# A change to a kernel

A Trainium2 kernel in raw Bass for eight cores. Each change is traced through the code before it is run; then its result is given, and at the end why.

## The inputs

From the reference program:

~~~python
D_MODEL = 1024
BATCH = 1
SEQ = 512
DEPTH = 1
GDN_HEADS = 4
GDN_DK = 64
GDN_DV = 64
GDN_CONV = 4
GDN_CHUNK = 64
MOBA_HEADS = 4
MOBA_HD = 64
MOBA_BLOCK = 256
MOBA_TOPK = 3
MOBA_QCHUNK = 32
MLA_HEADS = 4
MLA_Q_LORA = 192
MLA_KV_LORA = 128
MLA_NOPE = 64
MLA_ROPE = 32
MLA_V = 64
MLA_QBLOCK = 128
ROPE_THETA = 10000.0
S5_GROUP = 16
S5_GROUPS = 16
S5_WIDTH = S5_GROUP * S5_GROUPS
S5_STATE = 64
D_FF = 2816
FFN_CONV = 3
EPS = 1e-6
GDN_W = GDN_HEADS * GDN_DV
MOBA_W = MOBA_HEADS * MOBA_HD
MLA_W = MLA_HEADS * MLA_V
D_MIX = GDN_W + MOBA_W + MLA_W + S5_WIDTH
SPLITS = (GDN_HEADS * GDN_DK, GDN_HEADS * GDN_DK, GDN_W, GDN_W, GDN_HEADS, GDN_HEADS,
          MOBA_W, MOBA_W, MOBA_W,
          MLA_Q_LORA, MLA_KV_LORA, MLA_ROPE,
          S5_WIDTH)
N_IN = sum(SPLITS)
kernel_name = 'hymba_style_hybrid_trunk'
~~~

The reference program's inputs, by name, type and shape, before any split over the cores:

~~~text
x: float32 [1, 512, 1024]
norm1_g: float32 [1, 1024]
w_in: float32 [1, 1024, 2408]
gdn_conv_w: float32 [1, 4, 768]
gdn_a_log: float32 [1, 4]
gdn_dt_bias: float32 [1, 4]
gdn_norm_g: float32 [1, 64]
mla_q_norm_g: float32 [1, 192]
mla_w_uq: float32 [1, 192, 384]
mla_kv_norm_g: float32 [1, 128]
mla_w_ukv: float32 [1, 128, 512]
s5_lam_re: float32 [1, 16, 64]
s5_lam_im: float32 [1, 16, 64]
s5_b_re: float32 [1, 16, 64, 16]
s5_b_im: float32 [1, 16, 64, 16]
s5_c_re: float32 [1, 16, 16, 64]
s5_c_im: float32 [1, 16, 16, 64]
s5_d: float32 [1, 16, 16]
s5_log_dt: float32 [1, 16]
s5_glu_w: float32 [1, 256, 256]
s5_glu_b: float32 [1, 256]
w_out: float32 [1, 1024, 1024]
norm2_g: float32 [1, 1024]
ffn_w_up: float32 [1, 1024, 5632]
ffn_conv_w: float32 [1, 3, 5632]
ffn_w_down: float32 [1, 2816, 1024]
final_norm_g: float32 [1024]
~~~

## The kernel

This version passes the check below. Parts that the changes do not touch are left out, as marked.

~~~python
import math
from contextlib import ExitStack
import numpy as np
import concourse.bass as bass
from concourse import mybir
F32 = mybir.dt.float32
BF16 = mybir.dt.bfloat16
ALU = mybir.AluOpType
ACT = mybir.ActivationFunctionType
AX = mybir.AxisListType
CORES = 8
RING = 3
STRIP = 64
P = 128
L = 512
OWN = L // CORES
HALO = 2
WIN = OWN + HALO
W0 = L - WIN
PAD = WIN
D = 1024
KD = D // P
H = 4
HD = 64
PAIRS = H // 2
CH = 64
NCH = L // CH
QC = 2
QT = QC * CH
CONV = 4
QW = QT + CONV
LEVELS = 6
QLORA, KVLORA, ROPE, MLA_QK = 192, 128, 32, 96
G, GW, NS = 16, 16, 64
ST = G * NS // P
PROBS = 3
BLK = 4
DFF = 2816
JF = DFF // P
UPG = JF // 2
EPS = 1e-6
BIG = 1e30
ROUND = 1.5 * 2.0 ** 23
TWO_PI = (6.28125, 1.9350051879882812e-3, 3.0199159819567529e-7)
A_Q, A_K, A_V, A_Z, A_A, A_B, M_Q, M_K, M_V, C_Q, C_KV, C_KR, S_U = (
    0, 256, 512, 768, 1024, 1028, 1032, 1288, 1544, 1800, 1992, 2120, 2152)
MIX_ORDER = [0, 1, 6, 7, 2, 3, 4, 5]
WEAVE = """
m1.0.1 bt gkk.1 lt0 m2.0.1 lt1 uA:4 gkq.1 uA m1.0.2 lt2 gv.1 lt3 krope.0 uB:2 m2.0.2 uB:2 m1.1.0 uB:2
m1.0.3 uB:2 m1.1.1 z.0 su m2.0.3 m2.1.1 z.1 cq m1.0.4 horner.0 mk0:1 m1.1.2 mk0:2 m2.0.4 mk0:1 m2.1.2 mk0:1
m1.0.5 mk0:1 m1.1.3 mk0:2 m2.0.5 css m2.1.3 bu.0 yt.0 kvss m1.1.4 bu.1 zm:1 guw.0 zm:1 m2.1.4 zm:1 gpt.0 zm m1.1.5 scan.0 rec.0.0 mk1:2
m2.1.5 scan.1 rec.0.1 mk1:1 yt.1 scan.2 mk1:1 rec.0.2 mk1:1 cqn.0 guw.1 rec.0.3 mk1:1 rec.0.4 mk1:2 rec.0.5 mlaq gpt.1 y.0 rec.0.6 gelu.0 mlak0 rec.1.0
mlak1 rec.1.1 kcopy.0 glu.0 glu.1 mlavA gws.0 rec.1.2 mlavB gfin.0 rec.1.3 gout.0 score.0 rec.1.4 gfac.0
score.1 rec.1.5 gouT.0 score.2 diag.0 rec.1.6 out.2 gws.1 out.3 gfin.1 gout.1 gfac.1
pt.0 diag.1 score.3 out.0 pt.1 pv.0 gouT.1 diag.2 score.4 out.1 pt.2 pv.1 diag.3 score.5
pt.3 pv.2 diag.4 score.6 out.4 pt.4 pv.3 diag.5 score.7 out.5
pt.5 pv.4 diag.6 pt.6 pv.5 diag.7 pt.7 pv.6 out.6 pv.7 out.7
"""
CONSTS = [("ident", P), ("zeros", HALO), ("istack", CH), ("blockones", P), ("dmask", CH), ("level", LEVELS * CH),
# ... lines 60 to 65 left out
CONST_COLS = _at
VECS = [("n1", KD), ("n2", KD), ("conv", CONV * 6), ("qn", 2), ("kvn", 1), ("glub", 2), ("sd", 2), ("gn", 1), ("lre", ST),
# ... lines 68 to 72 left out
VEC_COLS = _at
UNIT = 4 * D
IN_UNITS = 6
U_TOK, U_LATE = 2, 5
U_OUT0 = IN_UNITS
U_FFN0 = U_OUT0 + 2
DPU = 4
DOWNS = -(-JF // DPU)
FFN_ORDER = [("up", 0), ("up", 1)]
for _n in range(DOWNS):
    FFN_ORDER += [("up", _g) for _g in (2 * _n + 2, 2 * _n + 3) if _g < UPG] + [("down", _n)]
UNITS = U_FFN0 + len(FFN_ORDER)
WARM = 3
UPW = 96
WIDE, WIDE_GROUPS = 1, 8
WUQ, WUKV, WGLU = 2 * D, 3 * D, 3 * D + 512
def constants(core):
    c = np.zeros((P, CONST_COLS), np.float32)
    def put(name, a):
        c[:a.shape[0], CO[name]:CO[name] + a.shape[1]] = a
# ... lines 93 to 115 left out
    put("ropec", np.tile(np.concatenate([cos, cos]), (4, 1)))
    put("ropes", np.tile(np.concatenate([-sin, sin]), (4, 1)))
# ... lines 118 to 122 left out
def vectors(a):
    v = np.zeros((P, VEC_COLS), np.float32)
    def put(name, arr, row=0, col=0):
        v[row:row + arr.shape[0], VO[name] + col:VO[name] + col + arr.shape[1]] = arr
# ... lines 127 to 134 left out
    put("gn", np.tile(a["gdn_norm_g"][0][:, None], (2, 1)))
# ... lines 136 to 152 left out
    def cols(at, n, width=P):
        t = np.zeros((KD, P, width), np.float32)
        t[:, :, :n] = w_in[:, at:at + n].reshape(KD, P, n)
        return t.transpose(1, 0, 2).reshape(P, KD * width)
    misc = np.zeros((KD, P, P), np.float32)
    for at, col, n in ((0, C_KR, 32), (32, C_KR + 16, 16), (48, C_KR, 16), (64, A_A, 4), (96, A_B, 4)):
        misc[:, :, at:at + n] = w_in[:, col:col + n].reshape(KD, P, n)
    misc = misc.transpose(1, 0, 2).reshape(P, D)
# ... lines 161 to 174 left out
    glu = a["s5_glu_w"][0].reshape(2, P, 256).transpose(1, 0, 2).reshape(P, 512)
# ... lines 176 to 187 left out
_INS = ["x", "norm1_g", "w_in", "gdn_conv_w", "gdn_a_log", "gdn_dt_bias", "gdn_norm_g", "mla_q_norm_g",
# ... lines 189 to 191 left out
def hybrid_core(nc, a):
    ctx = ExitStack()
    with ctx:
        def sb(name, shape, dt=F32):
            return ctx.enter_context(nc.sbuf_tensor(name, shape, dt))
        def sem(name):
            return ctx.enter_context(nc.semaphore(name))
        def sems(name):
            return [sem(f"{name}{p}") for p in range(PAIRS)]
# ... lines 201 to 203 left out
        spare = sb("spare", [P, UNIT])
        hT = sb("hT", [P, KD, PAD + L])
        rstd = sb("rstd", [P, L])
# ... lines 207 to 211 left out
        misc = sb("misc", [P, L])
        rows = sb("rows", [P, L])
# ... lines 214 to 220 left out
        GDN = 4 * 2 * L + 3 * L + 2 * 2 * QT
        expg = [sb(f"expg{p}", [P, QT]) for p in range(PAIRS)]
        glast = [sb(f"glast{p}", [P, NCH]) for p in range(PAIRS)]
        onorm = [sb(f"onorm{p}", [P, 2, QC]) for p in range(PAIRS)]
# ... lines 225 to 237 left out
        BC = 2 * ST * 2 * GW
# ... lines 239 to 253 left out
        arena = sb("arena", [P, PAIRS * GDN + S5T + 4 * ST * WIN])
        gdn = [arena[:, GDN * p:GDN * p + GDN] for p in range(PAIRS)]
# ... lines 256 to 261 left out
        g_all = gkv[:].rearrange("p j t -> p (j t)")[:, 0:JF * OWN].rearrange("p (j t) -> p j t", j=JF)
        rstd_row = gate[:, 0, :]
        def frame(k, first=0, n=L):
            return hT[:, k, PAD + first:PAD + first + n]
        blocks_of, stack_of = [], []
        for p in range(PAIRS):
            at, b, s = 0, {}, {}
            for n in ("KN", "LT", "KW", "KD"):
                b[n] = gdn[p][:, at:at + 2 * L].rearrange("p (c a i) -> p c a i", c=NCH, a=2)
                at += 2 * L
            for n in ("QD", "ATT"):
                b[n] = gdn[p][:, at:at + 2 * QT].rearrange("p (c a i) -> p c a i", c=QC, a=2)
                at += 2 * QT
            BLOCKED = at
            for n in ("DT", "M1", "U"):
                s[n] = gdn[p][:, at:at + L].rearrange("p (c i) -> p c i", c=NCH)
                at += L
            b["Y"] = b["V"] = b["KN"]
            b["W"] = b["LT"]
            s["X"] = s["DT"]
# ... lines 282 to 292 left out
        tmp = s5buf[:, S5T:S5T + 4 * ST * WIN]
        prod = tmp.rearrange("p (m s t) -> p m s t", m=4, s=ST)
        zprod = tmp[:, 0:4 * L].rearrange("p (m s b c) -> p m s b c", m=4, s=ST // 2, b=BLK)
        rotated = s5buf[:, 0:2 * ST * WIN].rearrange("p (r n) -> p r n", r=2)
        apart = s5buf[:, 2 * ST * WIN:3 * ST * WIN].rearrange("p (f m t) -> p f m t", f=2, m=4)
        rot4 = rotated.rearrange("p r (s t) -> p r s t", s=ST)
        late = spare[:]
        k96 = late[0:MLA_QK, 0:H * L].rearrange("p (h t) -> p h t", h=H)
        mlav = late[:, H * L:H * L + D].rearrange("p (b n) -> p b n", b=BLK)
        prob = [late[0:WIN, H * L + D + L * b:H * L + D + L * b + L] for b in range(PROBS - 1)] + [rows[0:WIN, :]]
        ropet = utok[:].rearrange("p b n -> p (b n)").rearrange("p (m t) -> p m t", m=2)
        x2T = utok[:].rearrange("p b n -> p (b n)")[:, 0:KD * WIN].rearrange("p (k t) -> p k t", k=KD)
        junk = mov[:].rearrange("p b n -> p (b n)")
        x2_squares = junk[:, 0:KD * WIN].rearrange("p (k t) -> p k t", k=KD)
        gain = rstd
        swapped = mix[0:32].rearrange("p k t -> p (k t)")[:, 0:L]
        y_sb = gkv[:].rearrange("p j t -> p (j t)")[:, JF * OWN:JF * OWN + L]
        slots = [[ring[:, r, :]] for r in range(RING)] + [[hT[:].rearrange("p k t -> p (k t)")[:, 0:UNIT]], [rot[:], s5w[:, 0:2 * D]]]
        slots += [[arena[:, UNIT * n:UNIT * n + UNIT]] for n in range(4)] + [[spare[:]]]
        S_FRAME, S_S5, S_GDN, S_S5BUF, S_SPARE = RING, RING + 1, RING + 2, RING + 5, RING + 6
        FFN_SLOTS = [S_FRAME, S_S5, S_S5BUF, U_LATE % RING, S_GDN, S_GDN + 1, S_GDN + 2, U_OUT0 % RING, S_SPARE,
                     (U_OUT0 + 1) % RING]
        ps = ctx.enter_context(nc.psum_tensor("ps", [P, 8 * L], F32))
        def bank(b, n=L, at=0):
            return ps[:, b * L + at:b * L + at + n]
        both_parts = ps[:, 4 * L:8 * L].rearrange("p (h q c a i) -> p h q c a i", h=2, q=PAIRS, c=NCH // 2, a=2)
        beta_k = utok[:].rearrange("p b n -> p (b n)").rearrange("p (c a i) -> p c a i", c=NCH, a=2)
        YT = ps[0:CH, 2 * L:4 * L].rearrange("p (c n) -> p c n", c=NCH)
        WB = ps[:, 2 * L:4 * L]
# ... lines 322 to 330 left out
        cleared, identity_set, blocks_clear, pad_clear, masks16 = (sem(n) for n in (
            "constants_set", "identity_set", "blocks_cleared", "pad_cleared", "bf16_masks_ready"))
# ... lines 333 to 338 left out
        pre_ps, pre_act, pre_dve, late_ps, late_act, late_dve = (sems(n) for n in (
            "operands_in_psum", "operands_by_scalar", "operands_by_vector", "outputs_in_psum", "outputs_by_scalar",
            "outputs_by_vector"))
        K_NORMED, DECAY_ARG, BETA_K, LT_DONE, KW_KD_DONE, ATT_DONE, BETA_V = range(1, 8)
        K_SUMS, GAMMA, BETA, KK, KQ, V_TOKENS = range(1, 7)
        K_SQUARES, K_FACTOR, G_LAST, G_EXP, K_HALF, K_BLOCKS, DECAY = range(1, 8)
        U_W, W_T, TRANSITIONS, W_STATE, O_PS, O_T = range(1, 7)
        U_DONE, W_DONE, WT_DONE, PT_DONE, O_SQUARES, O_FACTOR = range(1, 7)
        V_NEW, O_SUMS, O_HALF, O_NORMED, MIXED = range(1, 6)
        GATE_LOGS, GAMMAS, LAST_LESS_GAMMA, BETA_DECAY = range(1, 5)
        qd_ready, vbd_ready, m1_ps, m1_ready, x_ready, yt_ps, invT_ready, m2_ps, kv_ps, state_ready = (sems(n) for n in (
            "qd_blocks", "v_blocks", "m1_ps", "m1_ready", "inverse", "inverse_transposed", "inverse_blocks", "m2_ps",
            "state_ps", "state_ready"))
# ... lines 352 to 359 left out
        (cq_fac, kv_fac, cq_ready, kv_ready, q_copied, krot, kcopy) = (
            sem(n) for n in ("cq_factor", "ckv_factor", "cq_normed", "ckv_normed", "mla_q_copied", "rope_key",
                             "rope_key_copied"))
        sc_ps, sc_max, p_exp, diag_ready, pT_ps, pT_ready, pv_done, attmix = (sem(n) for n in (
            "scores", "scores_max", "prob_exp", "norm_diagonal", "prob_transposed", "probT_ready", "pv_done",
            "attention_mixed"))
# ... lines 366 to 371 left out
        def C(name, w=None, lo=0, hi=P, off=0):
            return const[lo:hi, CO[name] + off:CO[name] + off + (w or dict(CONSTS)[name])]
        def V(name, col=0, n=1, lo=0, hi=P):
            return vec[lo:hi, VO[name] + col:VO[name] + col + n]
        ident, istack = C("ident"), C("istack")
        S = lambda k: s5p[:, k, :]
        def blocks(t, c):
            return t[:, c].rearrange("p a i -> p (a i)")
        def flat(t):
            return t.rearrange("p c i -> p (c i)")
        def half(t, e):
            return t[HD * e:HD * e + HD]
        def ps3(b, n=NCH, at=0):
            return bank(b, n * CH, at).rearrange("p (c i) -> p c i", c=n)
        PARTS = {n: 8 for n in ("misc", "k0", "v0", "k1", "v1", "ckv", "mk0", "mk1", "mvA", "mvB", "uA", "uB")}
        PARTS.update(q=2, su=2, zm=4, cq=2)
        SUB = {"misc": (0, 0), "k0": (0, 1), "v0": (0, 2), "k1": (0, 3), "v1": (1, 0), "q": (1, 1), "ckv": (1, 3),
               "mk0": (5, 0), "mk1": (5, 1), "su": (3, 0), "zm": (4, 0), "cq": (3, 2)}
        SILU = ["k0", "v0", "q", "k1", "v1"]
        SIDE = {"qss": 2, "tok": 3}
        def done(name):
            return (side_done[name], 1) if name in SIDE else (tile_done, TN[name] + 1)
        def used(name):
            return (side_used[name], 1) if name in SIDE else (tile_used[TN[name] % 2], TN[name] // 2 + 1)
        def tile_bank(name):
            return SIDE[name] if name in SIDE else TN[name] % 2
        slot_of = [u % RING if u < U_FFN0 else FFN_SLOTS[(u - U_FFN0) % len(FFN_SLOTS)] for u in range(UNITS)]
        turn = [slot_of[:u + 1].count(slot_of[u]) for u in range(UNITS)]
        def loaded(u):
            return slot_loaded[slot_of[u]], 16 * len(slots[slot_of[u]]) * turn[u]
        def slot(u):
            return slots[slot_of[u]][0]
        def weights_at(u, at, n):
            pieces = slots[slot_of[u]]
            piece, at = divmod(at, UNIT // len(pieces))
            return pieces[piece][:, at:at + n]
        def tile(name):
            return [("proj", (name, i)) for i in range(PARTS.get(name, 1))] + [("evac", name)]
# ... lines 410 to 424 left out
        ORDER = [("rms", 0)] + tile("misc")[:8] + [("s5coef", 0), ("rmssum", 0), ("evac", "misc"), ("norm", 0), ("rows", 0)]
        ORDER += tile("k0") + [("rows", 1)] + tile("v0") + [("rows", 2), ("s5tab", 0)] + tile("q")
        ORDER += [("rows", 3), ("silu", "k0"), ("silu", "v0"), ("silu", "q"), ("identity", 0)] + tile("k1") + tile("tok")
# ... lines 428 to 433 left out
        OUTS = [arg for step, arg in ORDER if step == "out"]
        TILES = [arg for step, arg in ORDER if step == "evac" and arg not in SIDE]
        TN = {n: i for i, n in enumerate(TILES)}
        UNIT_FREE = {0: [done("k1")], 1: [done("ckv")], 2: [done("uB")], 3: [done("cq")], 4: [done("zm")],
                     5: [done("mlavB"), (glu_ps, 2)]}
        for n in range(2):
            UNIT_FREE[U_OUT0 + n] = [(out_done, max(i + 1 + (i == KD - 1) for i, k in enumerate(OUTS) if k // 4 == n))]
        for i, (part, n) in enumerate(FFN_ORDER):
            UNIT_FREE[U_FFN0 + i] = [(up_done if part == "up" else down_done, n + 1)]
        def slot_free(u):
            if turn[u] > 1:
                return UNIT_FREE[max(v for v in range(u) if slot_of[v] == slot_of[u])]
            first = {S_FRAME: [done("mk1")], S_SPARE: [(pv_done, 2 * H)], S_S5: [(y_ps, 1)], S_S5BUF: [(y_ps, 1)]}
            first.update({S_GDN + n: [(late_dve[p], MIXED) for p in range(1 if n == 0 else PAIRS)] for n in range(3)})
            return first.get(slot_of[u], [])
        def head_of(u):
            return u // H, u % H
        SCALE = (HD ** -0.5, MLA_QK ** -0.5)
        wide_free = {}
        last = None
# ... lines 454 to 469 left out
        def _(sp):
            sp.dma_start(n1[:], a["vectors"][:, 0:KD]).then_inc(s_n1, 16)
            for k in range(KD):
                sp.dma_start(frame(k), a["frame"][k]).then_inc(s_x[k], 16)
                if k == 0:
                    sp.dma_start(slot(0)[:, 0:D], a["weights"][0][:, 0:D]).then_inc(first_loaded[0], 16)
            sp.dma_start(vec[:], a["vectors"]).then_inc(s_vec, 16)
            for m in range(1, 3):
                sp.dma_start(slot(0)[:, D * m:D * m + D], a["weights"][0][:, D * m:D * m + D]).then_inc(first_loaded[m], 16)
            sp.dma_start(const[:], a["constants"]).then_inc(s_const, 16)
            sp.dma_start(slot(0)[:, 3 * D:], a["weights"][0][:, 3 * D:]).then_inc(loaded(0)[0], 16)
            for u in range(1, UNITS):
                for s, n in slot_free(u):
                    sp.wait_ge(s, n)
                if u == U_FFN0 + 1:
                    sp.wait_ge(*used("mlaq"))
                    sp.dma_start(x2T.rearrange("p k t -> p (k t)"), a["window"]).then_inc(s_win, 16)
                pieces = slots[slot_of[u]]
                n = UNIT // len(pieces)
                for i, piece in enumerate(pieces):
                    m = n if u < UNITS - 1 else min(n, D * (JF - DPU * (DOWNS - 1)) - n * i)
                    if m > 0:
                        sp.dma_start(piece[:, 0:m], a["weights"][u][:, n * i:n * i + m]).then_inc(loaded(u)[0], 16)
                if u == U_FFN0 + len(FFN_SLOTS):
                    sp.wait_ge(kv_ready, 1)
                    for hf in range(2):
                        sp.dma_start(gain[OWN * hf:OWN * hf + OWN, :],
                                     a["gain"][:, L * hf:L * hf + L].broadcast_to([OWN, L])).then_inc(s_gain, 16)
            sp.wait_ge(y_ready, 1)
            for hf in range(2):
                sp.dma_start(a["out"][:, L * hf:L * hf + L], y_sb[OWN * hf:OWN * hf + OWN, :]).then_inc(s_store, 16)
            sp.wait_ge(s_store, 32)
        @block.tensor
        def _(pe):
            def mm(out, lhsT, rhs, start=True, stop=True):
                return pe.matmul(out, lhsT, rhs, start=start, stop=stop)
            def strips(out, lhsT, rhs, start=True, stop=True):
                for at in range(0, lhsT.shape[-1], STRIP):
                    ins = mm(out[at:at + STRIP], lhsT[:, at:at + STRIP], rhs, start, stop)
                return ins
            def weights_of(name):
                if name in ("misc", "k0", "v0"):
                    pe.wait_ge(first_loaded[SUB[name][1]], 16)
                elif name in SUB:
                    pe.wait_ge(*loaded(SUB[name][0]))
                elif name in ("mvA", "mvB", "uA", "uB"):
                    pe.wait_ge(*loaded(U_TOK))
# ... lines 517 to 591 left out
            def inverse_transposed(p, l, key):
                s = stack_of[p]
                pe.wait_ge(x_ready[p], l + 1)
                if wide_free[key]:
                    pe.wait_ge(*wide_free[key])
                for c in range(NCH):
                    ins = pe.transpose(YT[:, c, :], s["X"][:, c], ident)
                ins.then_inc(yt_ps[p], 1)
            def col(p, c, w=CH, at=0):
                return bank(4 + p, w, at + w * c)
# ... lines 602 to 644 left out
                        ins = strips(bank(6 + p, CH, CH * c), blocks(blocks_of[p]["KN"], NCH - QC + c),
                                     gq[:, p, CH * c:CH * c + CH])
# ... lines 647 to 661 left out
                        ins = strips(col(p, c), blocks(blocks_of[p]["LT"], c), istack if l == 0 else stack_of[p]["X"][:, c])
# ... lines 663 to 701 left out
                    ins = strips(out, blocks(b["KD"], c), s["U"][:, c], True, c == 0)
# ... lines 703 to 719 left out
                        strips(col(p, c), blocks(b["QD"], c), s["state"][:, NCH - QC + c], True, False)
                        ins = strips(col(p, c), blocks(b["ATT"], c), s["vnew"][:, c], False, True)
# ... lines 722 to 726 left out
                        ins = strips(col(p, c, at=P), blocks(blocks_of[p]["QD"], c), istack)
# ... lines 728 to 851 left out
            def halves(lhsT, rhs, start, stop):
                for hf in range(2):
                    ins = mm(bank(0)[OWN * hf:OWN * hf + OWN], lhsT, rhs[hf], start, stop)
                return ins
            def down_part(n, u):
                pe.wait_ge(*loaded(u))
                if n == 0:
                    for k in range(4):
                        for hf in range(2):
                            mm(bank(0, P, P * k)[OWN * hf:OWN * hf + OWN], x2T[:, 4 * hf + k, HALO:WIN], ident, k == 0, False)
                for j in range(DPU * n, min(DPU * n + DPU, JF)):
                    if j % 2 == 0:
                        pe.wait_ge(g_ready, j // 2 + 1)
                    ins = halves(g_all[:, j], [weights_at(u, D * (j % DPU) + L * hf, L) for hf in range(2)], False,
                                 j == JF - 1)
                ins.then_inc(down_done, 1)
# ... lines 868 to 874 left out
        def _(act):
            chain_n = [0]
            def link(ins):
                chain_n[0] += 1
                ins.then_inc(act_step, 1)
                act.wait_ge(act_step, chain_n[0])
            def use_ln_exp():
                act.preload_act_table_set("natural_log_exp_and_others")
            use_ln_exp()
            act.wait_ge(cleared, 5)
            def inverse_blocks(p):
                for e in range(2):
                    act.activation(half(blocks_of[p]["Y"], e)[:, :, e, :], YT[:, :, CH * e:CH * e + CH],
                                   ACT.Copy).then_inc(invT_ready[p], 1)
            conv_n, mask_done = 0, False
            for step, arg in ORDER:
# ... lines 891 to 915 left out
                elif step == "evac":
# ... lines 917 to 934 left out
                    elif name == "qss":
                        act.wait_ge(*done(name))
                        link(act.activation(gqs[:].rearrange("p a t -> p (a t)"), bank(b, PAIRS * QT), ACT.Ln,
                                            bias=fixed[:, 0:1]))
# ... lines 939 to 950 left out
                    elif name in ("uA", "uB"):
                        act.wait_ge(pre_ps[PAIRS - 1], KK)
                        m = 2 * (name == "uB")
                        act.activation(utok[:, m:m + 2].rearrange("p m n -> p (m n)"), bank(b), ACT.Copy).then_inc(free, 1)
                    elif name == "ckv":
                        act.activation(ckv[:], bank(b), ACT.Copy)
                        act.activation(kvs[:], bank(b), ACT.Square).then_inc(free, 1)
                    elif name in ("mk0", "mk1"):
                        act.activation(mok[:, int(name[2])], bank(b), ACT.Copy).then_inc(free, 1)
# ... lines 960 to 979 left out
                    elif name == "mlaq":
                        for h in range(H):
                            e = h % 2
                            act.activation(q96[0:HD, h], bank(b, WIN, WIN * (h // 2))[HD * e:HD * e + HD],
                                           ACT.Copy).then_inc(q_copied, 1)
                    elif name in ("mlak0", "mlak1"):
                        for e in range(2):
                            ins = act.activation(k96[0:HD, 2 * int(name[-1]) + e], bank(b)[HD * e:HD * e + HD], ACT.Copy)
                        ins.then_inc(free, 1)
                    elif name in ("mlavA", "mlavB"):
                        m = 2 * (name == "mlavB")
                        act.activation(mlav[:, m:m + 2].rearrange("p m n -> p (m n)"), bank(b), ACT.Copy).then_inc(free, 1)
                elif step == "silu":
                    name = arg
                    if name in ("k0", "k1"):
                        act.preload_act_table(ACT.Silu)
                    if name == "k0":
                        act.wait_ge(k0_conv, 1)
# ... lines 998 to 1001 left out
                    if name == "q":
                        act.wait_ge(silu_done, SILU.index("q") + 1)
                        act.activation(gqs[:].rearrange("p a t -> p (a t)"), t, ACT.Square).then_inc(qsq, 1)
                elif step == "rows" and arg == 0:
                    act.wait_ge(*used("misc"))
                    act.wait_ge(s_vec, 16)
                    act.activation(aneg[64:68], V("alog", lo=64, hi=68), ACT.Exp)
# ... lines 1009 to 1018 left out
                elif step == "rows" and arg == 2:
# ... lines 1020 to 1022 left out
                    act.wait_ge(row_dve, LAST_LESS_GAMMA)
                    act.activation(rB, rows[0:4, :], ACT.Exp).then_inc(row_act, 1)
                    act.activation(rows[96:100, :], rD, ACT.Exp).then_inc(row_act, 1)
                elif step == "gnorm":
                    p = arg
                    t = flat(stack_of[p]["U"])
                    use_ln_exp()
                    act.wait_ge(silu_done, SILU.index(f"k{p}") + 1)
                    act.activation(t, gk[p], ACT.Square).then_inc(pre_act[p], 1)
                    act.wait_ge(pre_ps[p], K_SUMS)
                    link(act.activation(t, bank(4 + p), ACT.Ln, bias=fixed[:, 0:1]))
                    act.activation(t, t, ACT.Exp, scale=-0.5).then_inc(pre_act[p], 1)
                elif step == "gates":
                    p = arg
                    b, s = blocks_of[p], stack_of[p]
                    act.wait_ge(pre_ps[p], GAMMA)
                    act.activation(glast[p][:], ps3(6 + p)[:, :, CH - 1], ACT.Exp).then_inc(pre_act[p], 1)
                    act.activation(expg[p][:], bank(6 + p, QT, L - QT), ACT.Exp).then_inc(pre_act[p], 1)
                    act.wait_ge(pre_dve[p], K_NORMED)
                    act.wait_ge(blocks_clear, 2)
                    kk = gk[p].rearrange("p (c i) -> p c i", c=NCH)
                    for e in range(2):
                        act.activation(half(b["KN"], e)[:, :, e, :], half(kk, e), ACT.Copy).then_inc(pre_act[p], 1)
                    act.wait_ge(pre_dve[p], DECAY_ARG)
                    act.activation(flat(s["DT"]), flat(s["DT"]), ACT.Exp).then_inc(pre_act[p], 1)
                elif step in ("m1", "yt"):
                    p, l = (arg, LEVELS) if step == "yt" else arg
                    if l:
                        act.wait_ge(yt_ps[p], l)
                        inverse_blocks(p)
                elif step == "guw":
                    p = arg
                    act.wait_ge(late_ps[p], U_W)
                    act.activation(flat(stack_of[p]["U"]), bank(4 + p), ACT.Copy).then_inc(late_act[p], 1)
                    act.activation(blocks_of[p]["W"].rearrange("p c a i -> p (c a i)"), WB, ACT.Copy,
                                   scale=-1.0).then_inc(late_act[p], 1)
                elif step == "gpt":
                    p = arg
                    act.wait_ge(late_ps[p], W_T)
                    act.activation(blocks_of[p]["WT"].rearrange("p c a i -> p (c a i)"), bank(4 + p, 2 * QT),
                                   ACT.Copy).then_inc(late_act[p], 1)
                    act.wait_ge(late_ps[p], TRANSITIONS)
                    n = NCH - 1
                    act.activation(blocks_of[p]["Y"][:, 0:n].rearrange("p c a i -> p (c a i)"), WB[:, 0:P * n],
                                   ACT.Copy).then_inc(late_act[p], 1)
                elif step == "gout":
                    p = arg
                    act.wait_ge(late_ps[p], O_PS)
                    act.activation(flat(stack_of[p]["M1"])[:, 0:QT], bank(4 + p, QT), ACT.Square).then_inc(late_act[p], 1)
                elif step == "gfac":
                    p = arg
                    act.wait_ge(late_dve[p], O_SUMS)
                    link(act.activation(onorm[p][:, 1], onorm[p][:, 0], ACT.Ln, scale=1.0 / HD, bias=fixed[:, 0:1]))
                    act.activation(onorm[p][:, 1], onorm[p][:, 1], ACT.Exp, scale=-0.5).then_inc(late_act[p], 1)
                elif step == "gelu":
                    act.preload_act_table(ACT.Gelu_apprx_tanh)
# ... lines 1079 to 1086 left out
                    use_ln_exp()
                elif step == "score":
                    u = arg
                    m, h = head_of(u)
                    if u == 0:
                        act.wait_ge(*done("cq"))
                    if u >= PROBS:
                        act.wait_ge(pT_ps, u - PROBS + 1)
                    act.wait_ge(sc_max, u + 1)
                    act.activation(prob[u % PROBS], bank(6 + u % 2)[0:WIN], ACT.Exp, bias=smx[:, 1, u:u + 1], scale=SCALE[m],
                                   accum_out=smx[:, 2, u:u + 1]).then_inc(p_exp, 1)
                elif step == "pt":
                    u = arg
                    if u >= 2:
                        act.wait_ge(pv_done, u - 1)
                    act.wait_ge(pT_ps, u + 1)
                    act.activation(probT[:, u % 2].rearrange("p k q -> p (k q)"), bank(0, BLK * WIN),
                                   ACT.Copy).then_inc(pT_ready, 1)
                elif step == "pv" and arg % 2:
                    pr = arg // 2
                    act.wait_ge(pv_done, arg + 1)
                    act.activation(mix[:, 2 + pr], bank(1, WIN), ACT.Copy).then_inc(attmix, 1)
            for p in range(PAIRS):
                act.wait_ge(late_dve[p], MIXED)
            act.wait_ge(x2_ready, 2)
            act.activation(x2_squares, x2T, ACT.Square).then_inc(x2_sq, 1)
            act.wait_ge(row_ps, 1)
            link(act.activation(rstd_row, bank(6, WIN), ACT.Ln, scale=1.0 / D, bias=fixed[:, 0:1]))
            act.activation(rstd_row, rstd_row, ACT.Exp, scale=-0.5).then_inc(row_ready, 1)
            act.preload_act_table(ACT.Silu)
            def tile_of(g, m):
                return m // 2 * JF + 2 * g + m % 2
# ... lines 1119 to 1128 left out
            act.wait_ge(down_done, DOWNS)
            act.activation(junk[:, 0:L], bank(0), ACT.Square, accum_out=stat[:, 2:3]).then_inc(x3_sq, 1)
            act.wait_ge(x3_sum, 1)
            link(act.activation(stat[:, 3:4], bank(1, 1), ACT.Ln, scale=1.0 / D, bias=fixed[:, 0:1]))
            act.activation(stat[:, 3:4], stat[:, 3:4], ACT.Exp, scale=-0.5).then_inc(x3_fac, 1)
        @block.vector
        def _(dve):
            chain_n = [0]
            def link(ins):
                chain_n[0] += 1
                ins.then_inc(dve_step, 1)
                dve.wait_ge(dve_step, chain_n[0])
            def taps(dst, b, at, col, name):
                for tap, back in ((2, 1), (1, 2), (0, 3)):
                    n = dst.shape[1]
                    skip = max(0, back - at)
                    src = k0_raw[:, 0:n - skip] if name == "k0" else bank(b, n - skip, at + skip - back)
                    ins = dve.scalar_tensor_tensor(dst[:, skip:], src,
                                                   V("conv", 6 * tap + col), dst[:, skip:], ALU.mult, ALU.add)
                    if back < 3:
                        link(ins)
                return ins
            def tokc(q, p, e=None):
                v = tok[:] if e is None else tok[64 * e:64 * e + 64]
                return v[:, :, q, p:p + 1].broadcast_to([P if e is None else 64, NCH, CH])
            conv_n = 0
            for step, arg in ORDER:
# ... lines 1156 to 1281 left out
                    dve.tensor_tensor(gk[p], gk[p], flat(s["U"]), ALU.mult).then_inc(pre_dve[p], 1)
# ... lines 1283 to 1302 left out
                        ins = dve.tensor_tensor(hc(half(b["LT"], e)[:, :, e, :]), half(both_parts, e)[:, :, p, :, 0],
                                                hc(half(s["DT"], e)), ALU.mult)
# ... lines 1305 to 1315 left out
                        ins = dve.tensor_tensor(half(b["ATT"], e)[:, :, e, :], half(ps3(6 + p, QC), e),
                                                half(s["DT"], e)[:, NCH - QC:], ALU.mult)
                    ins.then_inc(pre_dve[p], 1)
                elif step == "gv":
                    p = arg
                    dve.wait_ge(pre_ps[p], V_TOKENS)
                    dve.tensor_tensor(stack_of[p]["U"], ps3(4 + p), tokc(1, p), ALU.mult).then_inc(pre_dve[p], 1)
                elif step == "m1":
                    p, l = arg
                    s = stack_of[p]
                    dve.wait_ge(m1_ps[p], l + 1)
                    mask = C("level", CH, off=CH * l).unsqueeze(1).broadcast_to([P, NCH, CH])
                    dve.tensor_tensor(s["M1"], ps3(4 + p), mask, ALU.mult).then_inc(m1_ready[p], 1)
                    if l == 0:
                        dve.wait_ge(m1_ready[p], 1)
                        dve.tensor_tensor(s["X"], istack.unsqueeze(1).broadcast_to([P, NCH, CH]), s["M1"],
                                          ALU.subtract).then_inc(x_ready[p], 1)
# ... lines 1333 to 1336 left out
                    dve.tensor_tensor(s["X"], s["X"], ps3(4 + p), ALU.subtract).then_inc(x_ready[p], 1)
                elif step == "rec":
                    p, c = arg
                    s = stack_of[p]
                    dve.wait_ge(kv_ps[p], c + 1)
                    kv = bank(4 + p, CH, 2 * P + CH * (c % 2))
                    if c == 0:
# ... lines 1344 to 1348 left out
                elif step == "gws":
                    p = arg
                    s = stack_of[p]
                    dve.wait_ge(late_ps[p], W_STATE)
                    dve.wait_ge(late_act[p], U_DONE)
                    dve.tensor_tensor(s["vnew"], s["U"][:, NCH - QC:], ps3(4 + p, QC, 3 * P), ALU.subtract).then_inc(late_dve[p], 1)
                elif step == "gout":
                    p = arg
                    dve.wait_ge(late_act[p], O_SQUARES)
                    dve.reduce_sum(onorm[p][:, 0], stack_of[p]["M1"][:, 0:QC], axis=AX.X).then_inc(late_dve[p], 1)
                elif step == "gfac":
                    p = arg
                    dve.wait_ge(late_act[p], O_FACTOR)
                    for e in range(2):
                        dve.tensor_tensor(half(blocks_of[p]["QD"], e)[:, :, e, :], half(ps3(4 + p, QC), e),
                                          half(onorm[p], e)[:, 1, :].unsqueeze(2).broadcast_to([HD, QC, HD]),
                                          ALU.mult).then_inc(late_dve[p], 1)
                elif step == "gouT":
                    p = arg
                    dve.wait_ge(late_ps[p], O_T)
                    dve.wait_ge(z_ready, 1)
                    dve.scalar_tensor_tensor(mix[:, p], bank(4 + p, WIN, P + QT - WIN), V("gn"), gz[:, p], ALU.mult,
                                             ALU.mult).then_inc(late_dve[p], 1)
                elif step == "z":
                    dve.wait_ge(z_ps, arg + 1)
# ... lines 1374 to 1430 left out
                elif step == "diag":
                    u = arg
                    dve.wait_ge(p_exp, u + 1)
                    if u >= PROBS:
                        dve.wait_ge(pT_ps, u - PROBS + 1)
                    link(dve.reciprocal(smx[:, 3, u:u + 1], smx[:, 2, u:u + 1]))
                    dve.tensor_scalar(diag[:, u % PROBS], C("ident", WIN, hi=WIN), smx[:, 3, u:u + 1], None,
# ... lines 1438 to 1470 left out
        def _(pool):
            chain_n = [0]
            def link(ins):
                chain_n[0] += 1
                ins.then_inc(pool_step, 1)
                pool.wait_ge(pool_step, chain_n[0])
            def copy(out, src):
                return pool.tensor_scalar(out, src, 1.0, 0.0, ALU.mult, ALU.add)
            pool.memset(rows[:], 0.0).then_inc(cleared, 1)
            pool.memset(fixed[:, 0:1], EPS).then_inc(cleared, 1)
            pool.memset(fixed[:, 1:2], math.log(HD ** -0.5)).then_inc(cleared, 1)
            pool.memset(fixed[:, 2:3], 1.0).then_inc(cleared, 1)
            pool.memset(ones[:], 1.0).then_inc(cleared, 1)
            pool.memset(hT[:, :, 0:PAD], 0.0).then_inc(pad_clear, 1)
            for p in range(PAIRS):
                pool.memset(gdn[p][:, 0:BLOCKED], 0.0).then_inc(blocks_clear, 1)
            link(pool.memset(ct.rearrange("p r s g c -> p (r s g c)"), 0.0))
            pool.wait_ge(s_vec, 16)
            for r in range(2):
                for g in range(2):
                    c_nat = V("c", ST * GW * r, ST * GW, lo=NS * g, hi=NS * g + NS).rearrange("p (s c) -> p s c", s=ST)
                    copy(ct[NS * g:NS * g + NS, r, :, g, :], c_nat).then_inc(ct_ready, 1)
                    pool.wait_ge(ct_ready, 2 * r + g + 1)
            for step, arg in ORDER:
# ... lines 1495 to 1521 left out
                elif step == "gates":
                    p = arg
                    pool.wait_ge(pre_act[p], G_EXP)
                    pool.wait_ge(q_ready, 1)
                    pool.wait_ge(blocks_clear, 2)
                    q = gq[:, p].rearrange("p (c i) -> p c i", c=QC)
                    eg = expg[p][:].rearrange("p (c i) -> p c i", c=QC)
                    for e in range(2):
                        pool.tensor_tensor(half(blocks_of[p]["QD"], e)[:, :, e, :], half(q, e), half(eg, e),
                                           ALU.mult).then_inc(qd_ready[p], 1)
# ... lines 1532 to 1578 left out
                        pool.wait_ge(unrot, 2 * arg)
                        m, op = ((0, ALU.add), (2, ALU.subtract))[arg - 1]
                        pool.tensor_tensor(prod[:, m], prod[:, m], prod[:, m + 1], op).then_inc(xs_ready, 1)
                        pool.wait_ge(xs_ready, arg)
                elif step == "kcopy":
                    pool.wait_ge(krot, 1)
                    for h in range(H):
                        copy(k96[HD:MLA_QK, h], misc[0:32]).then_inc(kcopy, 1)
                        pool.wait_ge(kcopy, h + 1)
            pool.wait_ge(sc_ps, H)
            pool.memset(h2T[:, :, WIN:], 0.0).then_inc(cols_clear, 1)
def kernel(**inputs):
    import numpy as _np
# ... lines 1592 to 1598 left out
    for core in range(CORES):
# ... lines 1600 to 1603 left out
    aps = {n: nc.dram_tensor(n, arr.shape, F32, kind="ExternalInput").ap() for n, arr in maps[0].items()}
    aps["out"] = nc.dram_tensor("out", (OWN, D), F32, kind="ExternalOutput").ap()
# ... lines 1606 to 1609 left out
~~~

## The check

Each version is built for the chip and then run in the instruction-level simulator with its race detector on. The run must end, and the outputs must be finite and agree with the reference within bounds. A version can fail by a data race, a semaphore race, a deadlock, NaN or inf, wrong values, a read of memory that it has not written, or a refusal by the build. The simulator fills memory that was never written with NaN and refuses most reads of bytes that still belong to an earlier tile.

## Change 1, to the kernel above

~~~diff
--- before.py
+++ after.py
@@ -48,9 +48,9 @@
 WEAVE = """
 m1.0.1 bt gkk.1 lt0 m2.0.1 lt1 uA:4 gkq.1 uA m1.0.2 lt2 gv.1 lt3 krope.0 uB:2 m2.0.2 uB:2 m1.1.0 uB:2
 m1.0.3 uB:2 m1.1.1 z.0 su m2.0.3 m2.1.1 z.1 cq m1.0.4 horner.0 mk0:1 m1.1.2 mk0:2 m2.0.4 mk0:1 m2.1.2 mk0:1
-m1.0.5 mk0:1 m1.1.3 mk0:2 m2.0.5 css m2.1.3 bu.0 yt.0 kvss m1.1.4 bu.1 zm:1 guw.0 zm:1 m2.1.4 zm:1 gpt.0 zm m1.1.5 scan.0 rec.0.0 mk1:2
-m2.1.5 scan.1 rec.0.1 mk1:1 yt.1 scan.2 mk1:1 rec.0.2 mk1:1 cqn.0 guw.1 rec.0.3 mk1:1 rec.0.4 mk1:2 rec.0.5 mlaq gpt.1 y.0 rec.0.6 gelu.0 mlak0 rec.1.0
-mlak1 rec.1.1 kcopy.0 glu.0 glu.1 mlavA gws.0 rec.1.2 mlavB gfin.0 rec.1.3 gout.0 score.0 rec.1.4 gfac.0
+m1.0.5 mk0:1 m1.1.3 mk0:2 m2.0.5 css m2.1.3 bu.0 yt.0 kvss m1.1.4 bu.1 mk1:3 m2.1.4 guw.0 mk1:3 m1.1.5 cqn.0 mk1:2 gpt.0 scan.0
+m2.1.5 rec.0.0 zm:1 yt.1 scan.1 rec.0.1 zm:1 scan.2 rec.0.2 zm:1 guw.1 rec.0.3 zm:1 rec.0.4 mlak0 rec.0.5 mlak1 kcopy.0 gpt.1 rec.0.6 mlavA y.0 rec.1.0
+gelu.0 mlavB gws.0 rec.1.1 mlaq gfin.0 rec.1.2 glu.0 glu.1 rec.1.3 gout.0 score.0 rec.1.4 gfac.0
 score.1 rec.1.5 gouT.0 score.2 diag.0 rec.1.6 out.2 gws.1 out.3 gfin.1 gout.1 gfac.1
 pt.0 diag.1 score.3 out.0 pt.1 pv.0 gouT.1 diag.2 score.4 out.1 pt.2 pv.1 diag.3 score.5
 pt.3 pv.2 diag.4 score.6 out.4 pt.4 pv.3 diag.5 score.7 out.5
@@ -265,14 +265,15 @@
             return hT[:, k, PAD + first:PAD + first + n]
         blocks_of, stack_of = [], []
         for p in range(PAIRS):
-            at, b, s = 0, {}, {}
+            at, b, s = (3 * L if p else 0), {}, {}
             for n in ("KN", "LT", "KW", "KD"):
                 b[n] = gdn[p][:, at:at + 2 * L].rearrange("p (c a i) -> p c a i", c=NCH, a=2)
                 at += 2 * L
             for n in ("QD", "ATT"):
                 b[n] = gdn[p][:, at:at + 2 * QT].rearrange("p (c a i) -> p c a i", c=QC, a=2)
                 at += 2 * QT
-            BLOCKED = at
+            BLOCKED = 4 * 2 * L + 2 * 2 * QT
+            at %= GDN
             for n in ("DT", "M1", "U"):
                 s[n] = gdn[p][:, at:at + L].rearrange("p (c i) -> p c i", c=NCH)
                 at += L
@@ -296,10 +297,9 @@
         rotated = s5buf[:, 0:2 * ST * WIN].rearrange("p (r n) -> p r n", r=2)
         apart = s5buf[:, 2 * ST * WIN:3 * ST * WIN].rearrange("p (f m t) -> p f m t", f=2, m=4)
         rot4 = rotated.rearrange("p r (s t) -> p r s t", s=ST)
-        late = spare[:]
-        k96 = late[0:MLA_QK, 0:H * L].rearrange("p (h t) -> p h t", h=H)
-        mlav = late[:, H * L:H * L + D].rearrange("p (b n) -> p b n", b=BLK)
-        prob = [late[0:WIN, H * L + D + L * b:H * L + D + L * b + L] for b in range(PROBS - 1)] + [rows[0:WIN, :]]
+        k96 = gdn[0][0:MLA_QK, 2 * L:2 * L + H * L].rearrange("p (h t) -> p h t", h=H)
+        mlav = gdn[0][:, BLOCKED:BLOCKED + D].rearrange("p (b n) -> p b n", b=BLK)
+        prob = [t[0:WIN, :] for t in (rows, misc, rstd)]
         ropet = utok[:].rearrange("p b n -> p (b n)").rearrange("p (m t) -> p m t", m=2)
         x2T = utok[:].rearrange("p b n -> p (b n)")[:, 0:KD * WIN].rearrange("p (k t) -> p k t", k=KD)
         junk = mov[:].rearrange("p b n -> p (b n)")
@@ -310,8 +310,9 @@
         slots = [[ring[:, r, :]] for r in range(RING)] + [[hT[:].rearrange("p k t -> p (k t)")[:, 0:UNIT]], [rot[:], s5w[:, 0:2 * D]]]
         slots += [[arena[:, UNIT * n:UNIT * n + UNIT]] for n in range(4)] + [[spare[:]]]
         S_FRAME, S_S5, S_GDN, S_S5BUF, S_SPARE = RING, RING + 1, RING + 2, RING + 5, RING + 6
-        FFN_SLOTS = [S_FRAME, S_S5, S_S5BUF, U_LATE % RING, S_GDN, S_GDN + 1, S_GDN + 2, U_OUT0 % RING, S_SPARE,
+        FFN_SLOTS = [S_SPARE, S_FRAME, S_S5, S_S5BUF, U_LATE % RING, S_GDN + 2, U_OUT0 % RING, S_GDN, S_GDN + 1,
                      (U_OUT0 + 1) % RING]
+        LOADS = [*range(1, U_LATE), U_FFN0, *range(U_LATE, U_FFN0), *range(U_FFN0 + 1, UNITS)]
         ps = ctx.enter_context(nc.psum_tensor("ps", [P, 8 * L], F32))
         def bank(b, n=L, at=0):
             return ps[:, b * L + at:b * L + at + n]
@@ -443,8 +444,9 @@
         def slot_free(u):
             if turn[u] > 1:
                 return UNIT_FREE[max(v for v in range(u) if slot_of[v] == slot_of[u])]
-            first = {S_FRAME: [done("mk1")], S_SPARE: [(pv_done, 2 * H)], S_S5: [(y_ps, 1)], S_S5BUF: [(y_ps, 1)]}
-            first.update({S_GDN + n: [(late_dve[p], MIXED) for p in range(1 if n == 0 else PAIRS)] for n in range(3)})
+            first = {S_FRAME: [done("mk1"), done("zm")], S_S5: [(y_ps, 1)], S_S5BUF: [(y_ps, 1)],
+                     S_GDN: [(sc_ps, 2 * H)], S_GDN + 2: [(kv_ps[1], NCH - 1)],
+                     S_GDN + 1: [(late_dve[0], MIXED), (late_dve[1], MIXED), (pv_done, 2 * H)]}
             return first.get(slot_of[u], [])
         def head_of(u):
             return u // H, u % H
@@ -478,10 +480,10 @@
                 sp.dma_start(slot(0)[:, D * m:D * m + D], a["weights"][0][:, D * m:D * m + D]).then_inc(first_loaded[m], 16)
             sp.dma_start(const[:], a["constants"]).then_inc(s_const, 16)
             sp.dma_start(slot(0)[:, 3 * D:], a["weights"][0][:, 3 * D:]).then_inc(loaded(0)[0], 16)
-            for u in range(1, UNITS):
+            for u in LOADS:
                 for s, n in slot_free(u):
                     sp.wait_ge(s, n)
-                if u == U_FFN0 + 1:
+                if u == U_FFN0 + 3:
                     sp.wait_ge(*used("mlaq"))
                     sp.dma_start(x2T.rearrange("p k t -> p (k t)"), a["window"]).then_inc(s_win, 16)
                 pieces = slots[slot_of[u]]
@@ -491,7 +493,7 @@
                     if m > 0:
                         sp.dma_start(piece[:, 0:m], a["weights"][u][:, n * i:n * i + m]).then_inc(loaded(u)[0], 16)
                 if u == U_FFN0 + len(FFN_SLOTS):
-                    sp.wait_ge(kv_ready, 1)
+                    sp.wait_ge(pT_ps, 2 * H)
                     for hf in range(2):
                         sp.dma_start(gain[OWN * hf:OWN * hf + OWN, :],
                                      a["gain"][:, L * hf:L * hf + L].broadcast_to([OWN, L])).then_inc(s_gain, 16)
@@ -983,11 +985,13 @@
                             act.activation(q96[0:HD, h], bank(b, WIN, WIN * (h // 2))[HD * e:HD * e + HD],
                                            ACT.Copy).then_inc(q_copied, 1)
                     elif name in ("mlak0", "mlak1"):
+                        act.wait_ge(late_ps[0], TRANSITIONS)
                         for e in range(2):
                             ins = act.activation(k96[0:HD, 2 * int(name[-1]) + e], bank(b)[HD * e:HD * e + HD], ACT.Copy)
                         ins.then_inc(free, 1)
                     elif name in ("mlavA", "mlavB"):
                         m = 2 * (name == "mlavB")
+                        act.wait_ge(yt_ps[0], LEVELS)
                         act.activation(mlav[:, m:m + 2].rearrange("p m n -> p (m n)"), bank(b), ACT.Copy).then_inc(free, 1)
                 elif step == "silu":
                     name = arg
@@ -1068,7 +1072,7 @@
                 elif step == "gout":
                     p = arg
                     act.wait_ge(late_ps[p], O_PS)
-                    act.activation(flat(stack_of[p]["M1"])[:, 0:QT], bank(4 + p, QT), ACT.Square).then_inc(late_act[p], 1)
+                    act.activation(flat(stack_of[p]["U"])[:, 0:QT], bank(4 + p, QT), ACT.Square).then_inc(late_act[p], 1)
                 elif step == "gfac":
                     p = arg
                     act.wait_ge(late_dve[p], O_SUMS)
@@ -1090,6 +1094,10 @@
                     m, h = head_of(u)
                     if u == 0:
                         act.wait_ge(*done("cq"))
+                    if u == 1:
+                        act.wait_ge(kcopy, H)
+                    if u == 2:
+                        act.wait_ge(kv_ready, 1)
                     if u >= PROBS:
                         act.wait_ge(pT_ps, u - PROBS + 1)
                     act.wait_ge(sc_max, u + 1)
@@ -1355,7 +1363,7 @@
                 elif step == "gout":
                     p = arg
                     dve.wait_ge(late_act[p], O_SQUARES)
-                    dve.reduce_sum(onorm[p][:, 0], stack_of[p]["M1"][:, 0:QC], axis=AX.X).then_inc(late_dve[p], 1)
+                    dve.reduce_sum(onorm[p][:, 0], stack_of[p]["U"][:, 0:QC], axis=AX.X).then_inc(late_dve[p], 1)
                 elif step == "gfac":
                     p = arg
                     dve.wait_ge(late_act[p], O_FACTOR)
@@ -1483,7 +1491,7 @@
             pool.memset(ones[:], 1.0).then_inc(cleared, 1)
             pool.memset(hT[:, :, 0:PAD], 0.0).then_inc(pad_clear, 1)
             for p in range(PAIRS):
-                pool.memset(gdn[p][:, 0:BLOCKED], 0.0).then_inc(blocks_clear, 1)
+                pool.memset(gdn[p][:, 3 * L * p:3 * L * p + BLOCKED], 0.0).then_inc(blocks_clear, 1)
             link(pool.memset(ct.rearrange("p r s g c -> p (r s g c)"), 0.0))
             pool.wait_ge(s_vec, 16)
             for r in range(2):
@@ -1582,6 +1590,7 @@
                         pool.wait_ge(xs_ready, arg)
                 elif step == "kcopy":
                     pool.wait_ge(krot, 1)
+                    pool.wait_ge(late_ps[0], TRANSITIONS)
                     for h in range(H):
                         copy(k96[HD:MLA_QK, h], misc[0:32]).then_inc(kcopy, 1)
                         pool.wait_ge(kcopy, h + 1)
~~~

### Trace

1. The hunks, in order.
- WEAVE: mk1 before zm; mlak0, mlak1, mlavA and mlavB before mlaq; the glu steps after gfin.0.
- Layout: pair 1's blocks start at 3*L, `at %= GDN` wraps its stacks, and BLOCKED is a constant.
- k96 and mlav move into gdn[0]; prob becomes rows, misc, rstd.
- FFN_SLOTS is reordered; LOADS puts unit U_FFN0 before unit 5.
- `slot_free`: new first-use waits for S_FRAME and the three S_GDN slots; S_SPARE has none.
- SP: the window load moves to U_FFN0+3; the gain load waits for pT_ps 8.
- ACT: new waits before the k96, mlav and prob writes; the gout scratch moves from M1 to U, on DVE too.
- Pool: the memset range follows the layout; kcopy waits for TRANSITIONS.

2. Layout by hand. L=512, QT=128, GDN = 4096+1536+512 = 6144, UNIT = 4096.
- Pair 0: KN 0-1024, LT 1024-2048, KW 2048-3072, KD 3072-4096, QD 4096-4352, ATT 4352-4608, DT 4608-5120, M1 5120-5632, U 5632-6144.
- Pair 1, local: KN 1536-2560, LT 2560-3584, KW 3584-4608, KD 4608-5632, QD 5632-5888, ATT 5888-6144. Then `at` = 6144 and wraps to 0: DT 0-512, M1 512-1024, U 1024-1536.
- Pair 1 in the arena (plus 6144): DT 6144-6656, M1 6656-7168, U 7168-7680, KN 7680-8704, LT 8704-9728, KW 9728-10752, KD 10752-11776, QD 11776-12032, ATT 12032-12288.

Do the views overlap or run out? No: they end at 12288 = 2*GDN.

3. Is the cleared range right? BLOCKED = 4*2*512 + 2*2*128 = 4608. Pair 0 clears 0:4608, pair 1 clears 1536:6144, which is exactly KN through ATT. This closes.

4. k96 is gdn[0] columns 1024-3072, the LT/W and KW of pair 0. Are these dead? ACT waits `late_ps[0], TRANSITIONS` before copying, and Pool waits for the same count before its rows 64-95. KW is read for W_T and W for the transitions, both at or before that count on TensorE, whose matmuls complete in program order. KD at 3072-4096 is outside, so the recurrence keeps it. Where WT, state and vnew live is in left-out lines, so no claim is made on them.

5. mlav is gdn[0] 4608-5632, the DT/X and M1 of pair 0. ACT waits `yt_ps[0], LEVELS`. That sixth transposition reads X for the last time among the printed lines; M1's earlier level products precede it on PE. The gout scratch would have hit mlav in M1 and now uses U columns 0:128. Is U still needed there? gws reads only `s["U"][:, NCH - QC:]`, and the KD products that read U precede W_STATE and O_PS on PE. ACT waits for O_PS before the square. This holds.

6. prob buffers. u=0,3,6 use rows, u=1,4,7 misc, u=2,5 rstd. Can misc still hold the rotary key? Score 1 waits `kcopy, H`, the four reads of `misc[0:32]`. For rstd, score 2 waits `kv_ready, 1`, the count that used to guard overwriting the same rstd with gain. Reuse waits `pT_ps, u - PROBS + 1`. The gain load into rstd waits pT_ps 8, after every probability transpose. The printed lines order these.

7. Load order. U_FFN0 = 8, so LOADS = 1,2,3,4,8,5,6,7,9,10,... Unit 8 goes to spare, which no longer holds k96, mlav or prob and needs no wait. Unit 5 uses ring slot 2 after unit 2; unit 6 slot 0 after cq; unit 7 slot 1 after zm. out.2 and out.3 need unit 6, and cq is done early. Unit 9 waits mk1 and zm for hT, both projection readers. Unit 10 waits y_ps, and unit 11 y_ps and used("mlaq"). None of these waits needs an FFN unit, so no cycle appears.

8. Unit 12 reuses ring slot 2 after unit 5 with `[done("mlavB"), (glu_ps, 2)]`. mlaq now follows mlavB; is its weight read covered? The woven order puts mlaq before glu.0 and glu.1 on PE, so glu_ps 2 follows its matmuls. Closed.

9. Unit 13 = U_FFN0+5 goes to FFN_SLOTS[5] = S_GDN+2, arena 8192-12288, first use. SP waits `(kv_ps[1], NCH - 1)`, that is 7. The DMA writes all 4096 columns (`piece[:, 0:m]`, m = 4096). By step 2 this covers the upper half of pair 1's KN, then LT, KW, KD, QD and ATT. What still reads these after kv_ps[1] reaches 7?
- rec c waits `kv_ps[p], c + 1`; rec.1.6 therefore consumes count 7. Its weave position is before `out.2 gws.1 out.3 gfin.1 gout.1 gfac.1`.
- gfin.1 on PE then runs `strips(col(p, c), blocks(b["QD"], c), s["state"]...` and `blocks(b["ATT"], c), s["vnew"]`.
- gfac.1 on DVE writes `half(blocks_of[p]["QD"], e)`.
- gouT.1's transposition reads `blocks(blocks_of[p]["QD"], c), istack`.

QD.1 (11776-12032) and ATT.1 (12032-12288) are both inside the slot.

10. Does any earlier SP wait cover those accesses? SP's waits before unit 13 are cq, zm, mk1, y_ps 1, used("mlaq"), mlavB and glu_ps 2. All of these occur in the weave before rec.1.3, so none implies gfin.1. The old guard was `(late_dve[p], MIXED)` for both pairs; MIXED comes after gouT, so it covered QD and ATT. The new entry for S_GDN+2 removed it, and only S_GDN+1 keeps it. Unit 14's out_done wait comes after unit 13 is issued. Nothing in gfin.1, gfac.1 or gouT.1 waits for this DMA either. Only a reassignment of QD and ATT in the left-out lines after the layout could move them; the printed loop places them here.

11. The remaining slots. S_GDN (0-4096) holds k96 columns and pair 0's KN and KD; sc_ps 8 follows every score, and recurrence 0 is far earlier on PE. S_GDN+1 (4096-8192) holds pair 0's QD, ATT, mlav and U, and pair 1's DT, M1, U and first half of KN. It waits MIXED for both pairs and pv_done 8. Both are covered.

12. Weighing. The reordering and the moved MLA buffers are ordered by the waits in steps 4 to 8. The fault is step 9: the DMA of unit 13 writes 8192-12288 after kv_ps[1]=7, while PE reads QD and ATT of pair 1 and DVE writes QD of pair 1, with no semaphore path between them. Wrong values could follow if the load lands early, but the unordered pair exists on every schedule. The forecast is that the race detector reports it first.

Verdict before the run: it fails with a data race (chance of passing: 8 in 100).

### Result

The version failed with a data race.

~~~text
RaceCondition: Single-core race (core 0)
READ(arena) without proper synchronization with prior op WRITE(arena) that updates weights_loaded7 to 16, but this READ only waited on weights_loaded7 >= 0. The prior op is SDMA packets on HWDGE queue of SP (qSPDynamicHW) engines 0,1,2,3,4,5,6,7,8,9,10,11,12,13,14,15 (#29 on engine 0).
Prior Instruction I-94 :  SP DMACopy wait:S[state_ps1]>=7 out=[dt.float32@arena_set+8192:[[16448, 128], [1, 4096]]] in=[dt.float32@weights_set+6815744:[[4096, 128], [1, 4096]]] queue=qSPDynamicHW mode=Copy oob_is_err=True cce_op=AluOpType.bypass single_packet=False ant_dge_precooked=True  update:S[weights_loaded7]+=16
Current Instruction I-1418 :  PE Matmult wait:S[outputs_by_vector1]>=1 out=[dt.float32@ps_set+2560:[[4096, 64], [1, 64]]] in=[dt.float32@gkv_set+1920:[[2048, 128], [1, 64]], dt.float32@arena_set+11776:[[16448, 128], [1, 64]]] start_tensor_calc=True stop_tensor_calc=False tile_size=(128, 64) tile_position=(0, 0) 
~~~

## Trying a fix

Steps 9 and 10 found this fault: I-94 loads unit 13 into 8192-12288 (`weights_loaded7`) after `state_ps1` 7, while I-1418, in gfin.1 after V_NEW, reads QD of pair 1 at 11776. The first-use wait has to cover gouT.1's transposition; `late_dve[1]` at MIXED does.

~~~diff
--- before.py
+++ after.py
@@ -446,5 +446,5 @@
                 return UNIT_FREE[max(v for v in range(u) if slot_of[v] == slot_of[u])]
             first = {S_FRAME: [done("mk1"), done("zm")], S_S5: [(y_ps, 1)], S_S5BUF: [(y_ps, 1)],
-                     S_GDN: [(sc_ps, 2 * H)], S_GDN + 2: [(kv_ps[1], NCH - 1)],
+                     S_GDN: [(sc_ps, 2 * H)], S_GDN + 2: [(late_dve[1], MIXED)],
                      S_GDN + 1: [(late_dve[0], MIXED), (late_dve[1], MIXED), (pv_done, 2 * H)]}
             return first.get(slot_of[u], [])
~~~

MIXED follows the transposition that last reads QD of pair 1, and so gfin.1 and the QD writes of gfac.1. SP now blocks there before unit 13, but units 5 to 12 are already issued and gouT.1 needs no later unit, so no cycle arises. The count 5 is one that SP already awaits for S_GDN+1. The remaining risk is an alias in the left-out lines, such as WT or state under k96 or mlav, which this race could have hidden. Chance of passing: 88 in 100.

The patched version passed the check.

The pass confirms that MIXED of pair 1 orders the load behind the QD and ATT accesses; the patched version was not run on a chip. It cures the fault and keeps the rest of the change, but gives up unit 13's load overlapping pair 1's output steps. That MIXED follows the transposition rests on TensorE raising `(late_ps[1], O_T)` after it, in left-out lines. If those lines also hold the transposition until `O_NORMED`, a wait for `(late_ps[1], O_T)` would release the slot one DVE step earlier; no run tried it.

## Why change 1 failed

The detector's rule decides: a write and a read of the same bytes by instructions of different engines need a semaphore path between them, and a count covers only what precedes it. Before the change, MIXED of both pairs protected this slot. The Trainium skill's DMA page says that DMA engines do not wait on semaphores and that any wait happens on the issuing sequencer before dispatch; SP's wait for `(kv_ps[1], NCH - 1)` does not cover these accesses, so a chip could read FFN weights as QD, or lose weights under the later DVE write to QD. Not run.

The trace in hindsight. The forecast was right. Step 9 decided it, building on step 2's layout, and step 10 showed that no earlier SP wait covers the reader. The message confirms the pair, the address and the count.

One sentence of step 10 is false as written: its list of SP's waits before unit 13 leaves out `done("k1")`, `done("ckv")` and `done("uB")`, which `UNIT_FREE` has units 3, 4 and 5 wait for. All three tiles are projected before the late steps, so the conclusion stands. Step 6 says that the printed lines order the prob buffers, but it does not check that the earlier readers of `rows` are done now that score 0 writes it. Steps 4, 5, 8, 9 and 10 take TensorE's order from the weave, whose assembly and some PE branches are partly left out. Step 4 also leaves the places of WT, state and vnew open.

The patched version keeps the layout and the k96, mlav, prob and load-order hunks, so its pass shows no further fault in them in the simulator; it tests none of them alone. The DVE write to QD that step 12 names is the same fault, and the new wait covers it too.

To carry over. When a change gives a DMA slot its own, earlier release wait, list every view inside the slot's address range and check that the awaited count, or an earlier wait of the issuing engine, follows the last reader and writer of each one, not only of the buffers the wait was chosen for.
